# Token mixing with a chunked two-direction recurrence, then routed experts

A Trainium2 kernel in raw Bass, and a series of changes to it. Each change is traced through the code, then its result is given.

The printed `mixing` phase walks `KT` = 8 channel tiles; for each tile PE projects eight weight slots, builds 64-token chunk products, inverts them by a product series and runs a seven-step scan in both directions. ACT and DVE evacuate PSUM, Pool does side products, and SP is the queue that refills the single-buffered weight slots `zw`. While tile j is solved, `ahead(j + 1, n)` issues the 32 matmuls of the next tile's K and V projections into `K_BANK` (2) and `V_BANK` (7), banks that `state(1)` and `EPI` also use. Counting semaphores such as `z_mm`, `ssq_dn`, `s_dn` and `var_dn` order the engines, and `Steps` makes its engine wait for each instruction passed to it. Later phases project the result, route tokens and run the experts.

## The inputs

The reference program's inputs, by name, type and shape:

~~~text
x: float32 [1, 256, 1024]
c: float32 [1, 1024]
ctx: float32 [1, 256, 1024]
c_ctx: float32 [1024]
w_ada: float32 [1, 1024, 6144]
b_ada: float32 [1, 6144]
norm_pre_mix: float32 [1, 1024]
norm_post_mix: float32 [1, 1024]
norm_pre_ffn: float32 [1, 1024]
norm_post_ffn: float32 [1, 1024]
w_in: float32 [1, 1024, 8576]
mu_shift: float32 [1, 3456]
w0: float32 [1, 2, 1024]
w_decay_up: float32 [1, 2, 64, 1024]
a0: float32 [1, 2, 1024]
w_iclr_up: float32 [1, 2, 64, 1024]
k_k: float32 [1, 1024]
k_a: float32 [1, 1024]
r_k: float32 [1, 16, 64]
w_gate_up: float32 [1, 128, 1024]
ln_x_w: float32 [1, 1024]
ln_x_b: float32 [1, 1024]
conv_w: float32 [1, 3, 1024]
w_out: float32 [1, 1024, 1024]
w_router: float32 [1, 1024, 32]
b_router: float32 [1, 32]
w_exp_in: float32 [1, 32, 1024, 2048]
b_exp_in: float32 [1, 32, 2048]
w_exp_out: float32 [1, 32, 1024, 1024]
b_exp_out: float32 [1, 32, 1024]
~~~

## The kernel

This version passes the check below. Parts that the changes do not touch are left out, as marked.

~~~python
from contextlib import ExitStack, contextmanager
import numpy as np
import concourse.bass as bass
from concourse import mybir
F32 = mybir.dt.float32
F32R = mybir.dt.float32r
I32 = mybir.dt.int32
ALU = mybir.AluOpType
ACT = mybir.ActivationFunctionType
AX = mybir.AxisListType.X
P = 128
D = 1024
KT = D // P
NTOK = 256
T = 2 * NTOK
TT = NTOK // P
GRID_W = 64
C = 64
NC = T // C
NL = NC // 2
NE = 32
HALF = 64
EXTRA = 16
NJOB = NE + EXTRA
TOPK = 4
FF = D
LORA = 64
EPS = 1e-6
GN_EPS = 64e-5
BLK = 32
DECAY_C = -0.5 * float(np.exp(-0.5))
BIG = 1.0e6
K_OFF, V_OFF, DEC_OFF, ICL_OFF, R_OFF, GL_OFF = 0, 1024, 2048, 2176, 2304, 3328
GB_OFF, GC_OFF, XIN_OFF, GA_OFF, GBR_OFF = 3456, 4480, 5504, 6528, 7552
SHARED = [DEC_OFF, ICL_OFF, GL_OFF]
PER_TILE = [K_OFF, V_OFF, R_OFF, GA_OFF, GBR_OFF, GB_OFF, GC_OFF, XIN_OFF]
NSLOT = len(PER_TILE)
HOST_PAR = ["mu_k", "mu_v", "mu_r", "w0_0", "w0_1", "a0_0", "a0_1", "k_k", "k_a", "r_k", "ln_w", "ln_b",
            "cw0", "cw1", "cw2", "npm"]
DERIVED = ["hw0_0", "hw0_1", "ha0_0", "ha0_1", "hka", "omka", "hrk"]
MIX = ["om", "q0", "q1", "q2", "q3", "prev", "next"]
PAR = {n: i for i, n in enumerate(HOST_PAR + DERIVED + [f"{m}_{t}" for t in "kvr" for m in MIX])}
NHOST, NPAR = len(HOST_PAR), len(PAR)
CONST = {}
# ... lines 45 to 50 left out
NCONST = _n
def constants():
    out = np.zeros((P, NCONST), np.float32)
    def put(name, a):
        o, w = CONST[name]
        out[:, o:o + w] = a
# ... lines 57 to 83 left out
class Region:
    def __init__(self, tensor, start, end, more=None):
        self.tensor, self.at, self.end, self.more = tensor, start, end, more
    def take(self, *shape):
        n = int(np.prod(shape))
        if self.at + n > self.end and self.more is not None:
            return self.more.take(*shape)
        v = self.tensor[:, self.at:self.at + n]
        self.at += n
        assert self.at <= self.end, (self.at, self.end)
        if len(shape) == 2:
            v = v.rearrange("p (a b) -> p a b", b=shape[1])
        if len(shape) == 3:
            v = v.rearrange("p (a b c) -> p a b c", b=shape[1], c=shape[2])
        return v
@contextmanager
def phase_semaphores(nc):
    given = []
    def sem(name):
        given.append(nc.alloc_semaphore(name))
        return given[-1]
    yield sem
    nc.clear_and_free_semaphores(given)
    nc.all_engine_barrier()
class Steps:
    def __init__(self, eng, own):
        self.eng, self.own, self.count = eng, own, {}
    def __call__(self, ins, sem=None):
        sem = self.own if sem is None else sem
        self.count[sem.name] = self.count.get(sem.name, 0) + 1
        ins.then_inc(sem, 1)
        self.eng.wait_ge(sem, self.count[sem.name])
SLOTS = 12
RAW = 12
MIXED = 3
ARENA = 41 * 1024 + 768 - RAW * 2048
def build(nc, a):
    with ExitStack() as ctx:
        sb = lambda n, s, dt=F32: ctx.enter_context(nc.sbuf_tensor(n, s, dt))
# ... lines 123 to 125 left out
        MT = sb("MT", [P, KT, NTOK])
        modT = sb("modT", [P, 48, 2])
        npost = sb("npost", [P, 3, KT])
        PS = ctx.enter_context(nc.psum_tensor("PS", [P, 8, 512], F32))
        zw_loaded = [ctx.enter_context(nc.semaphore(f"zw_loaded{s}")) for s in range(NSLOT)]
        lu_loaded = ctx.enter_context(nc.semaphore("lu_loaded"))
# ... lines 132 to 135 left out
        bin_loaded = ctx.enter_context(nc.semaphore("bin_loaded"))
# ... lines 137 to 142 left out
        raw_in = [ctx.enter_context(nc.semaphore(f"raw_in{q}")) for q in range(RAW)]
        shared.update(raw=raw, raw_in=raw_in)
        with nc.sbuf_tensor("arena", [P, ARENA], F32) as arena:
# ... lines 146 to 151 left out
def adaln(nc, a, k, par, xl, modT, npost, raw, arena, PS, zw, hT, free, cst, zw_loaded, **_):
    with ExitStack() as ctx:
# ... lines 154 to 173 left out
        def tile_of(i):
            return xc[:, i, :] if i < TT else xl[:, i - TT, :]
# ... lines 176 to 190 left out
        def _(pool):
            pool.dma_start(cT, a["cT"]).then_inc(small_in, 16)
            pool.dma_start(par[:, 0:NHOST, :], a["par"]).then_inc(small_in, 16)
            pool.dma_start(bada, a["b_ada"]).then_inc(small_in, 16)
            pool.dma_start(npost[:, :, :], a["npost"]).then_inc(small_in, 16)
# ... lines 196 to 214 left out
        def _(pe):
            pe.wait_ge(consts_in, 16)
            for i in range(4):
                pe.wait_ge(xn_ready, i + 1)
                for kt in range(KT):
                    if kt % 4 == 0 and i > 0:
                        pe.wait_ge(xt_ev, 2 * (i - 1) + kt // 4 + 1)
                    ins = nc.tensor.transpose(PS[:, 4 + kt // 4, (kt % 4) * P:(kt % 4 + 1) * P],
# ... lines 223 to 294 left out
def mixing_weights(nc, step, k, out, mu):
    for q in range(4):
        nc.vector.tensor_scalar(out(f"q{q}"), mu, k("cls")[:, q:q + 1], None, ALU.mult)
    step(nc.vector.tensor_scalar(out("om"), mu, -1.0, 1.0, ALU.mult, ALU.add))
    nc.vector.tensor_tensor(out("prev"), out("q0"), out("q2"), ALU.add)
    step(nc.vector.tensor_tensor(out("next"), out("q1"), out("q3"), ALU.add))
# ... lines 301 to 319 left out
def mixing(nc, a, k, par, MT, raw, arena, PS, zw, hT, free, zw_loaded, lu_loaded, **_):
    with ExitStack() as ctx:
# ... lines 322 to 330 left out
        AL, BE, KA = ([r.take(NC, C) for d in (0, 1)] for _ in range(3))
        RH_two = [[r.take(NL, C) for d in (0, 1)] for b in (0, 1)]
        KK, KD = r.take(T), [r.take(T) for d in (0, 1)]
        PC_two = [r.take(2 * NC) for b in (0, 1)]
        AT, BT, KTK = ([r.take(NC, C) for d in (0, 1)] for _ in range(3))
        VT = r.take(NC, C)
        NF, NP = ([r.take(NC, C) for d in (0, 1)] for _ in range(2))
        EF2, KF2 = r.take(2 * NC, C), r.take(2 * NC, C)
        EF, KF = ([v[:, d * NC:(d + 1) * NC, :] for d in (0, 1)] for v in (EF2, KF2))
        RB, RK = ([r.take(NL, C) for d in (0, 1)] for _ in range(2))
        YY = [r.take(NC, C) for d in (0, 1)]
        SS = r.take(2, NC - 1, C)
        GAT, ZB, ZX = r.take(T), r.take(T), r.take(T)
        gy_two, cv_two = ([r.take(NTOK) for b in (0, 1)] for _ in range(2))
        ys, yc, yq, bo, cu, ct = (r.take(NTOK) for _ in range(6))
        root = r.take(1)
        chunks = lambda v: v.rearrange("p (c t) -> p c t", t=C)
        Q0P, Q0F = [chunks(v) for v in TW], [chunks(v) for v in TA]
        Q1P, Q1F = [chunks(v) for v in CUM], [chunks(v) for v in E2]
        WT, X, U2, UN2 = NF, NP, EF2, KF2
        U0, UN = EF, KF
        TP, ET = Q0P, Q0F
        mu_in, seq0 = sem("mu_in"), sem("dve_prelude")
        shared_mm, shared_om, shared_dn, lora_ready = (sem(n) for n in ("shared_mm", "shared_om", "shared_dn", "lora_ready"))
        names = ["z_mm", "omk_ev", "omv_ev", "omr_ev", "k_dn", "v_dn", "r_dn", "lora_mm", "tw_ev", "ta_ev", "sq_ev", "ssq_mm",
                 "ssq_dn", "nrm_ev", "kk_dn", "cum_dn", "e_ev", "gate_mm", "gat_ev", "zb_ev", "zx_ev", "feat_dn", "vt_mm", "vt_ev",
                 "bon_dn", "read_dn", "y_mm", "y_ev", "mean_mm", "yc_dn", "yq_ev", "var_mm", "var_dn", "std_ev", "bonus_dn",
                 "pool_seq", "conv_dn", "kd_dn", "rk_dn", "dve_seq", "act_seq", "y1_dn", "mt_dn", "u_mm", "un_dn", "s_mm", "s_dn"]
        JOBS = ["G1", "G2", "G3", "G4", "AT", "N2P", "N2F", "BT", "KT", "Y2", "N4P", "N4F", "Y4", "N8P", "N8F",
                "Y8", "N16P", "Y16", "TP", "X", "ET", "Y64", "WT", "U0"]
        names += [f"{j}_{w}" for j in JOBS for w in ("mm", "ev")]
        S = {n: sem("m_" + n) for n in names}
        order = [list(range(NC)), list(range(NL - 1, -1, -1)) + list(range(NC - 1, NL - 1, -1))]
        H = [slice(C * h, C * h + C) for h in (0, 1)]
        bank = {"c": (0, 1), "a": (3, 5), "b": (4, 6)}
        SHARED_BANK, K_BANK, V_BANK, R_BANK = (0, 1, 3), 2, 7, 1
        LORA_BANK, GATES, BC, XG = (3, 5, 4, 6), 3, 5, 4
        STATE_BANK, EPI = (0, 2), 7
        bk = lambda n, d: PS[:, bank[n][d], :].rearrange("p (c t) -> p c t", t=C)
        k2 = lambda n: k(n).unsqueeze(1).broadcast_to([P, NC, C])
        c_ = lambda j, n: par[:, PAR[n], j:j + 1]
        both = lambda c0, c1: slice(c0, NC + c1 + 1, NC + c1 - c0)
        state = lambda w: PS[:, STATE_BANK[w], 0:2 * C].rearrange("p (d t) -> p d t", t=C)
        block = ctx.enter_context(nc.Block())
# ... lines 375 to 392 left out
        def _(pool):
            step = Steps(pool, S["pool_seq"])
            tt, ts = nc.gpsimd.tensor_tensor, nc.gpsimd.tensor_scalar
            for j in range(KT):
                cv, gy = cv_two[j % 2], gy_two[j % 2]
                pool.wait_ge(S["k_dn"], j + 1)
                if j:
                    pool.wait_ge(S["bon_dn"], j)
                for d in (0, 1):
                    pool.wait_ge(S["ta_ev"], 2 * j + d + 1)
# ... lines 403 to 421 left out
        def _(act):
            A = nc.scalar.activation
            step = Steps(act, S["act_seq"])
            def mix(name, out, b, n, j):
                step(A(out, PS[:, b, 0:n], ACT.Copy, scale=c_(j, f"om_{name}")), S[f"om{name}_ev"])
            def square(j):
                act.wait_ge(S["k_dn"], j + 1)
                if j:
                    act.wait_ge(S["feat_dn"], 2 * j)
                step(A(KK, k_sh, ACT.Square, scale=c_(j, "k_k")), S["sq_ev"])
            def norm(j):
                act.wait_ge(S["ssq_dn"], j + 1)
                step(A(KK, KK, ACT.Sqrt), S["nrm_ev"])
            def features(j):
                act.wait_ge(S["z_mm"], NSLOT * j + 3)
                if j:
                    act.wait_ge(S["bon_dn"], j)
                mix("r", r_sh, R_BANK, NTOK, j)
                for d in (0, 1):
# ... lines 441 to 446 left out
                if j > 1:
                    act.wait_ge(S["bonus_dn"], j - 1)
                mix("v", v_two[j % 2], V_BANK, T, j)
                for d in (0, 1):
# ... lines 451 to 460 left out
                step(A(ZX, PS[:, XG, :], ACT.Copy), S["zx_ev"])
            for i, o in enumerate((twT, laT, sgT)):
                n = NTOK if i == 2 else T
                act.wait_ge(shared_mm, i + 1)
# ... lines 465 to 475 left out
            for j in range(KT):
                def halves(job, out, d, b):
                    act.wait_ge(S[f"{job}_mm"], (1 if job == "vt" else 2) * j + d + 1)
                    src = PS[:, b, :].rearrange("p (q n) -> p q n", n=P)
                    to = out.rearrange("p (q e) c -> p q e c", e=2)
                    for h in (0, 1):
                        for e in (0, 1):
                            ins = A(to[H[h], :, e, :], src[H[e], :, H[h]], ACT.Copy)
                            if (h, e) != (1, 1):
                                step(ins)
                    step(ins, S[f"{job}_ev"])
                def copy(job, out, d, b, scale=1.0):
                    act.wait_ge(S[f"{job}_mm"], 2 * j + d + 1)
                    step(A(out[d], bk(b, d), ACT.Copy, scale=scale), S[f"{job}_ev"])
                def spread(j):
                    act.wait_ge(S["yc_dn"], j + 1)
                    step(A(yq, yc, ACT.Square), S["yq_ev"])
                    act.wait_ge(S["var_dn"], j + 1)
                    step(A(yq, yq, ACT.Sqrt), S["std_ev"])
                halves("vt", VT, 0, bank["a"][0])
                if j:
                    spread(j - 1)
                for d in (0, 1):
                    halves("AT", AT[d], d, bank["a"][d])
# ... lines 500 to 506 left out
                for job, out, b in (("N4P", Q1P, "a"), ("N4F", Q1F, "b"), ("N8P", Q0P, "a"), ("N8F", Q0F, "b"),
                                    ("N16P", Q1P, "a"), ("TP", TP, "c"), ("X", X, "a"), ("ET", ET, "b"),
                                    ("WT", WT, "a")):
                    if job == "N8P" and j < KT - 1:
                        act.wait_ge(S["z_mm"], NSLOT * (j + 1) + 1)
                        act.wait_ge(S["kd_dn"], 2 * j + 2)
                        mix("k", k_sh, K_BANK, T, j + 1)
                    if job == "N16P" and j < KT - 1:
                        square(j + 1)
                    if job == "X" and j < KT - 1:
                        norm(j + 1)
                    for d in (0, 1):
# ... lines 519 to 523 left out
                step(A(root, k("ones")[:, 0:1], ACT.Sqrt))
                act.wait_ge(S["y_mm"], j + 1)
                step(A(ys, PS[:, EPI, 0:NTOK], ACT.Copy), S["y_ev"])
                if j == KT - 1:
                    spread(j)
        @block.tensor
        def _(pe):
            mm = nc.tensor.matmul
            def zblock(slot, out, t0, N, signal):
                for kt in range(KT):
                    ins = mm(out, zw[:, slot, kt, :], hT[:, kt, t0:t0 + N], start=kt == 0, stop=kt == KT - 1)
                ins.then_inc(signal, 1)
            def loaded(s, j):
                pe.wait_ge(zw_loaded[s], 16 * (j + (2 if s < 3 else 1)))
            def ahead(j, n):
                if j == KT:
                    return
                s, half, kt = n // (2 * KT), n // KT % 2, n % KT
                if n % (2 * KT) == 0:
                    loaded(s, j)
                    if s == 0 and j > 1:
                        pe.wait_ge(S["s_dn"], (NC - 1) * (j - 1))
                    if s == 1 and j > 1:
                        pe.wait_ge(S["var_dn"], j - 1)
                        pe.wait_ge(S["bonus_dn"], j - 1)
                cols = slice(half * NTOK, (half + 1) * NTOK)
                ins = mm(PS[:, (K_BANK, V_BANK)[s], cols], zw[:, s, kt, :], hT[:, kt, cols], start=kt == 0, stop=kt == KT - 1)
                if (kt, half) == (KT - 1, 1):
                    ins.then_inc(S["z_mm"], 1)
            def squares(j):
                pe.wait_ge(S["sq_ev"], j + 1)
                mm(PS[:, K_BANK, :], k("heads"), KK, start=True, stop=True).then_inc(S["ssq_mm"], 1)
            def receptance(j):
                loaded(2, j)
                if j:
                    pe.wait_ge(S["Y64_ev"], 2 * j)
                zblock(2, PS[:, R_BANK, 0:NTOK], NTOK, NTOK, S["z_mm"])
            def loras(j):
                pe.wait_ge(lu_loaded, 16 * (j + 1))
                if j:
                    pe.wait_ge(S["WT_ev"], 2 * j)
                    pe.wait_ge(S["U0_ev"], 2 * j)
                for i, src in enumerate((twT, laT)):
                    for d in (0, 1):
                        mm(PS[:, LORA_BANK[2 * i + d], :], lu[H[d], i, :], src[H[d], :], start=True, stop=True).then_inc(S["lora_mm"], 1)
            def fill(j, n):
                s, kt = 3 + n // KT, n % KT
                if kt == 0:
                    loaded(s, j)
                    if s in (3, 5):
                        pe.wait_ge(S["tw_ev"], 2 * j + (1 if s == 3 else 2))
                    if s == 7:
                        pe.wait_ge(S["ta_ev"], 2 * j + 1)
                b, half = ((GATES, 0), (GATES, 1), (BC, 0), (BC, 1), (XG, 0))[s - 3]
                ins = mm(PS[:, b, half * NTOK:(half + 1) * NTOK], zw[:, s, kt, :], hT[:, kt, NTOK:T], start=kt == 0, stop=kt == KT - 1)
                if kt == KT - 1:
                    ins.then_inc(S["z_mm"], 1)
                    if s == 7:
                        mm(PS[:, XG, NTOK:T], lu[:, 2, :], sgT, start=True, stop=True).then_inc(S["gate_mm"], 1)
            for s, (t0, N) in enumerate(((0, T), (0, T), (NTOK, NTOK))):
                pe.wait_ge(zw_loaded[s], 16)
                zblock(s, PS[:, SHARED_BANK[s], 0:N], t0, N, shared_mm)
            for n in range(4 * KT):
                ahead(0, n)
            pe.wait_ge(shared_dn, 3)
            receptance(0)
            pe.wait_ge(lora_ready, 2)
            loras(0)
            squares(0)
            for n in range(5 * KT):
                fill(0, n)
            RUNS = {"Y8": (16, 20), "TP": (20, 24), "Y64": (24, 28), "WT": (28, 32)}
            for j in range(KT):
                def run(start, end):
                    for n in range(start, end):
                        ahead(j + 1, n)
                def waits(d, *products):
                    for n in products:
                        pe.wait_ge(S[n], 2 * j + d + 1)
                def unit(job, b, d, lhsT, rhs):
                    out = bk(b, d)
                    for c in range(NC):
                        for h in (0, 1):
                            ins = mm(out[H[h], c, :], lhsT[H[h], c, :], rhs[H[h], c, :], start=True, stop=True)
                    ins.then_inc(S[f"{job}_mm"], 1)
                def turn(job, b, src):
                    for q in range(NC // 2):
                        ins = nc.tensor.transpose(PS[:, b, q * P:(q + 1) * P], src[:, 2 * q:2 * q + 2, :], k("ident"))
                    ins.then_inc(S[f"{job}_mm"], 1)
                def mean(j):
                    pe.wait_ge(S["y_ev"], j + 1)
                    mm(PS[:, EPI, NTOK:T], k("headmean"), ys, start=True, stop=True).then_inc(S["mean_mm"], 1)
                def var_and_bonus(j):
                    pe.wait_ge(S["yq_ev"], j + 1)
                    pe.wait_ge(S["yc_dn"], j + 1)
                    pe.wait_ge(S["bon_dn"], j + 1)
                    mm(PS[:, EPI, 0:NTOK], k("headmean"), yq, start=True, stop=True)
                    mm(PS[:, EPI, NTOK:T], k("heads"), bo, start=True, stop=True).then_inc(S["var_mm"], 1)
                RH = RH_two[j % 2]
                pe.wait_ge(S["v_dn"], j + 1)
                pe.wait_ge(S["gat_ev"], j + 1)
                turn("vt", bank["a"][0], chunks(v_two[j % 2]))
                pe.wait_ge(S["r_dn"], j + 1)
                for d in (0, 1):
                    waits(d, "feat_dn")
                    unit("G1", "c", d, BE[d], AL[d])
                run(0, 8)
                if j:
                    mean(j - 1)
                for d in (0, 1):
                    if d == 0:
                        pe.wait_ge(S["vt_ev"], j + 1)
                    else:
                        pe.wait_ge(S["zb_ev"], j + 1)
                    unit("G2", "a", d, AL[d], BE[d])
                for d in (0, 1):
                    if d == 0:
                        pe.wait_ge(S["zx_ev"], j + 1)
                    unit("G3", "b", d, KA[d], AL[d])
                for d in (0, 1):
                    waits(d, "G1_ev")
                    out = bk("c", d)
                    for c in range(NL):
                        for h in (0, 1):
                            mm(out[H[h], c, :], BE[d][H[h], NL + c, :], RH[d][H[h], c, :], start=True, stop=True)
                            ins = mm(out[H[h], NL + c, :], KA[d][H[h], NL + c, :], RH[d][H[h], c, :], start=True, stop=True)
                    ins.then_inc(S["G4_mm"], 1)
                run(8, 16)
                if j:
                    var_and_bonus(j - 1)
                for d in (0, 1):
                    waits(d, "G2_ev")
                    turn("AT", bank["a"][d], AL[d])
                for d in (0, 1):
                    waits(d, "G3_ev")
                    unit("N2P", "b", d, NF[d], NP[d])
                for d in (0, 1):
                    waits(d, "G4_ev")
                    unit("N2F", "c", d, NP[d], NF[d])
                for job, b, src, before in (("BT", "a", BE, "AT_ev"), ("KT", "b", KA, "N2P_ev")):
                    for d in (0, 1):
                        waits(d, before)
                        turn(job, bank[b][d], src[d])
                for job, b, lhsT, rhs, need in (
                    ("Y2", "c", Q0P, YY, ("N2F_ev", "y1_dn")),
                    ("N4P", "a", Q0F, Q0P, ("BT_ev",)),
                    ("N4F", "b", Q0P, Q0F, ("KT_ev",)),
                    ("Y4", "c", Q1P, YY, ("N4P_ev", "Y2_ev")),
                    ("N8P", "a", Q1F, Q1P, ("N4F_ev",)),
                    ("N8F", "b", Q1P, Q1F, ()),
                    ("Y8", "c", Q0P, YY, ("N8P_ev", "Y4_ev")),
                    ("N16P", "a", Q0F, Q0P, ("N8F_ev",)),
                    ("Y16", "b", Q1P, YY, ("N16P_ev", "Y8_ev")),
                    ("TP", "c", YY, None, ("Y16_ev",)),
                    ("X", "a", KF, [VT, VT], ()),
                    ("ET", "b", EF, TP, ("TP_ev",)),
                    ("Y64", "c", ET, YY, ("ET_ev",)),
                    ("WT", "a", AT, YY, ("Y64_ev", "X_ev")),
                    ("U0", "b", YY, X, ()),
                ):
                    if job in RUNS:
                        run(*RUNS[job])
                    if job == "TP" and j < KT - 1:
                        squares(j + 1)
                    for d in (0, 1):
                        waits(d, *need)
                        if rhs is None:
                            out = bk(b, d)
                            for c in range(NC):
                                for h in (0, 1):
                                    ins = mm(out[H[h], c, :], lhsT[d][H[h], c, :], k("ident")[H[h], H[h]], start=True, stop=True)
                            ins.then_inc(S[f"{job}_mm"], 1)
                        else:
                            unit(job, b, d, lhsT[d], rhs[d])
                def out_rows(n):
                    kt, i, half = n // 4, n // 2 % 2, n % 2
                    if n == 0:
                        pe.wait_ge(S["WT_ev"], 2 * KT)
                        pe.wait_ge(S["U0_ev"], 2 * KT)
                        pe.wait_ge(S["mt_dn"], KT - 1)
                    if n % 4 == 0:
                        loaded(kt, KT)
                    mm(PS[:, MIXED + 2 * i + half, :], MT[:, kt, i * P:(i + 1) * P],
                       zw[:, kt, 4 * half:4 * half + 4, :], start=kt == 0, stop=False, skip_group_check=True)
                def between(n, of):
                    if j < KT - 1:
                        for m in range(5 * KT * n // of, 5 * KT * (n + 1) // of):
                            fill(j + 1, m)
                    else:
                        for m in range(28 * n // of, 28 * (n + 1) // of):
                            out_rows(m)
                if j < KT - 1:
                    receptance(j + 1)
                    loras(j + 1)
                GAPS = 2 * NC - 2
                gap = 0
                for d in (0, 1):
                    waits(d, "WT_ev", "U0_ev")
                pe.wait_ge(S["Y64_ev"], 2 * j + 1)
                if j < KT - 1:
                    pe.wait_ge(S["ssq_dn"], j + 2)
                for i in range(NC):
                    if i > 0:
                        pe.wait_ge(S["s_dn"], (NC - 1) * j + i)
                        for d in (0, 1):
                            c = order[d][i]
                            for h in (0, 1):
                                ins = mm(state(0)[H[h], d, :], WT[d][H[h], c, :], SS[H[h], d, i - 1, :], start=True, stop=True)
                        ins.then_inc(S["u_mm"], 1)
                        between(gap, GAPS)
                        gap += 1
                    if i == NC - 1:
                        break
                    for d in (0, 1):
                        c = order[d][i]
                        for h in (0, 1):
                            out = state(1)[H[h], d, :]
                            if i > 0:
                                mm(out, k("ident")[H[h], H[h]], SS[H[h], d, i - 1, :], start=d == 0, stop=False, skip_group_check=True)
                            mm(out, KTK[d][H[h], c, :], VT[H[h], c, :], start=i == 0 and d == 0, stop=False, skip_group_check=True)
                    if i > 0:
                        pe.wait_ge(S["un_dn"], (NC - 1) * j + i)
# ... lines 746 to 753 left out
                if j < KT - 1:
                    pe.wait_ge(S["v_dn"], j + 2)
                pe.wait_ge(S["read_dn"], j + 1)
                pe.wait_ge(S["un_dn"], (NC - 1) * (j + 1))
                for c in range(NL):
                    for h in (0, 1):
# ... lines 760 to 764 left out
                        ins = mm(out, VT[H[h], NL + c, :], RK[0][H[h], c, :], start=False, stop=True)
                ins.then_inc(S["y_mm"], 1)
                if j == KT - 1:
                    mean(j)
                    var_and_bonus(j)
        @block.vector
        def _(dve):
# ... lines 772 to 778 left out
            prelude(tt(mx["next"], mx["q1"], mx["q3"], ALU.add))
            for i, o in enumerate((twT, laT, sgT)):
                n = NTOK if i == 2 else T
                dve.wait_ge(shared_om, i + 1)
# ... lines 783 to 785 left out
            def keys(j):
                dve.wait_ge(S["omk_ev"], j + 1)
                yield from qshift(nc, step, PS[:, K_BANK, :], k_sh, lambda m: c_(j, m + "_k"), S["k_dn"])
            def norms(j):
                dve.wait_ge(S["ssq_mm"], j + 1)
                step(ts(KK, PS[:, K_BANK, :], 1e-24, None, ALU.max), S["ssq_dn"])
                dve.wait_ge(S["nrm_ev"], j + 1)
                step(nc.vector.reciprocal(KK, KK))
                step(stt(out=KK, in0=k_sh, scalar=c_(j, "k_k"), in1=KK, op0=ALU.mult, op1=ALU.mult), S["kk_dn"])
            def features(j):
                RH, PC = RH_two[j % 2], PC_two[j % 2]
# ... lines 797 to 807 left out
                for d in (0, 1):
# ... lines 809 to 816 left out
                    yield
                    ahead, behind = (slice(1, C), slice(0, C - 1)) if d == 0 else (slice(0, C - 1), slice(1, C))
                    edge, last = (0, C - 1) if d == 0 else (C - 1, 0)
                    step(tt(AL[d][:, :, ahead], kk[:, :, ahead], e1[:, :, behind], ALU.mult))
                    yield
                    step(nc.vector.tensor_copy(AL[d][:, :, edge:edge + 1], kk[:, :, edge:edge + 1]))
# ... lines 823 to 829 left out
            def centre(j):
                dve.wait_ge(S["mean_mm"], j + 1)
                dve.wait_ge(S["y_ev"], j + 1)
                step(tt(yc, ys, PS[:, EPI, NTOK:T], ALU.subtract), S["yc_dn"])
            def spread(j):
                dve.wait_ge(S["var_mm"], j + 1)
                step(ts(yq, PS[:, EPI, 0:NTOK], GN_EPS, None, ALU.add), S["var_dn"])
                step(tt(bo, PS[:, EPI, NTOK:T], v_two[j % 2][:, NTOK:T], ALU.mult), S["bonus_dn"])
                step(ts(bo, bo, c_(j, "ln_b"), None, ALU.add))
            def merge(j):
                dve.wait_ge(S["std_ev"], j + 1)
                step(nc.vector.reciprocal(yq, yq))
                step(tt(yc, yc, yq, ALU.mult))
                step(stt(out=yc, in0=yc, scalar=c_(j, "ln_w"), in1=bo, op0=ALU.mult, op1=ALU.add))
                dve.wait_ge(S["conv_dn"], j + 1)
                step(tt(yc, yc, gy_two[j % 2], ALU.mult))
                step(tt(MT[:, j, :], yc, cv_two[j % 2], ALU.add), S["mt_dn"])
            for _ in keys(0):
                pass
            norms(0)
            for _ in features(0):
                pass
            for j in range(KT):
                PC = PC_two[j % 2]
                for d in (0, 1):
                    dve.wait_ge(S["G1_mm"], 2 * j + d + 1)
                    step(tt(NF[d], bk("c", d), k2(f"nF{d}"), ALU.mult))
                    step(tt(EF[d], bk("c", d), k2(f"eF{d}"), ALU.mult), S["G1_ev"])
                if j:
                    centre(j - 1)
                for d in (0, 1):
                    dve.wait_ge(S["G2_mm"], 2 * j + d + 1)
                    step(tt(NP[d], bk("a", d), k2(f"nP{d}"), ALU.mult), S["G2_ev"])
                for d in (0, 1):
                    dve.wait_ge(S["G3_mm"], 2 * j + d + 1)
                    step(tt(KF[d], bk("b", d), k2(f"sF{d}"), ALU.mult), S["G3_ev"])
                for d in (0, 1):
                    dve.wait_ge(S["G4_mm"], 2 * j + d + 1)
                    kl = k(f"iF{d}").unsqueeze(1).broadcast_to([P, NL, C])
                    step(tt(RB[d], bk("c", d)[:, 0:NL, :], kl, ALU.mult))
                    step(tt(RK[d], bk("c", d)[:, NL:NC, :], kl, ALU.mult), S["G4_ev"])
                if j:
                    spread(j - 1)
                for d in (0, 1):
                    for h in (0, 1):
                        eye = k("ident")[H[h], H[h]].unsqueeze(1).broadcast_to([C, NC, C])
                        step(tt(YY[d][H[h]], NF[d][H[h]], eye, ALU.add), S["y1_dn"] if h else None)
                if j:
                    merge(j - 1)
                for job, b in (("Y2", "c"), ("Y4", "c"), ("Y8", "c"), ("Y16", "b")):
                    for d in (0, 1):
                        dve.wait_ge(S[f"{job}_mm"], 2 * j + d + 1)
                        step(tt(YY[d], YY[d], bk(b, d), ALU.add), S[f"{job}_ev"])
                    if job == "Y2":
                        step(tt(RK[0], RK[0], RK[1], ALU.add), S["read_dn"])
                        step(tt(bo, KD[0][:, NTOK:T], KD[1][:, NTOK:T], ALU.add))
                        step(stt(out=bo, in0=bo, scalar=c_(j, "hrk"), in1=r_sh, op0=ALU.mult, op1=ALU.mult), S["bon_dn"])
                    if job == "Y4" and j < KT - 1:
                        for _ in keys(j + 1):
                            pass
                    if job == "Y16" and j < KT - 1:
                        norms(j + 1)
                for d in (0, 1):
# ... lines 893 to 895 left out
                def between(n):
                    for _ in range(n):
                        next(others, None)
                for i in range(NC):
# ... lines 900 to 906 left out
                    dve.wait_ge(S["s_mm"], (NC - 1) * j + i + 1)
                    step(tt(SS[:, :, i, :], state(1), PC[:, w].unsqueeze(2).broadcast_to([P, 2, C]), ALU.mult), S["s_dn"])
                    between(2)
                for _ in others:
                    pass
            centre(KT - 1)
            spread(KT - 1)
            merge(KT - 1)
NOSLOT = 1024.0
ROWS = (0, 1, 2, 7)
def project(nc, a, k, par, xl, MT, modT, npost, raw, raw_in, arena, PS, zw, cst, zw_loaded, table, jobs, count, bin_,
            bin_loaded, rowv, **_):
    with ExitStack() as ctx:
# ... lines 920 to 943 left out
        S = {n: sem("c_" + n) for n in names}
        block = ctx.enter_context(nc.Block())
        @block.sync
        def _(sp):
            sp.dma_start(wr, a["w_router"].rearrange("(q p) n -> p q n", p=P)).then_inc(S["in_small"], 16)
            sp.dma_start(br, a["b_router"].partition_broadcast(P)).then_inc(S["in_small"], 16)
            sp.dma_start(bout[0:NE, :], a["b_exp_out"]).then_inc(S["in_small"], 16)
            for h in range(2):
                sp.dma_start(bin_[h * NE:(h + 1) * NE, :, :], a["b_exp_in"][h]).then_inc(bin_loaded, 16)
            for s in range(SLOTS):
                sp.dma_start(raw[:, s, :], a["w_exp"][s]).then_inc(raw_in[s], 16)
        @block.tensor
        def _(pe):
# ... lines 957 to 984 left out
            mm(PS[:, 4, 0:NE], k("before"), sel[:, 0, :], start=True, stop=True)
            for n, (w0, w1) in enumerate((("ones", "before"), ("ones", "ones"))):
                if n == 0:
                    mm(PS[:, 4, NE:2 * NE], k(w0), sel[:, 0, :], start=True, stop=False)
# ... lines 989 to 1021 left out
        def _(act):
            A = nc.scalar.activation
# ... lines 1024 to 1144 left out
def experts(nc, a, k, xl, MT, raw, raw_in, PS, table, jobs, count, bin_, bin_loaded, rowv, **_):
    with ExitStack() as ctx:
        sem = ctx.enter_context(phase_semaphores(nc))
        sb = lambda n, s, dt=F32: ctx.enter_context(nc.sbuf_tensor(n, s, dt))[tuple(slice(None) for _ in s)]
# ... lines 1149 to 1157 left out
        names = ["cur_dn", "take_dn", "bsel_dn", "b_mm", "ga_mm", "hg_ev", "gate_dn", "gu_rd", "sig_ev", "up_dn", "act_dn",
                 "at_mm", "at_ev", "y_mm", "y_ev", "back_dn", "bt_mm", "bt_ev", "sc_mm", "cleared", "ss_ev", "ms_dn", "sd_ev",
                 "out_dn", "out_in", "dve_seq", "act_seq"]
        S = {n: sem("e_" + n) for n in names}
        H = [slice(HALF * h, HALF * h + HALF) for h in (0, 1)]
        GU, HG, TR = 4, 6, 7
        Y = HG
# ... lines 1165 to 1170 left out
            def fetch(e, s):
                src = a["w_exp"][bass.ds(e * SLOTS + s, 1)].rearrange("o p n -> p (o n)")
                sp.dma_start(raw[:, s, :], src).then_inc(raw_in[s], 16)
# ... lines 1174 to 1191 left out
        def _(pe):
            mm = nc.tensor.matmul
            n = load(pe)
            def gather():
                for kt in range(KT):
                    for i in range(TT):
                        ins = mm(PS[:, HG, kt * HALF:(kt + 1) * HALF], h2[:, i, kt * P:(kt + 1) * P], take[:, i, :],
                                 start=i == 0, stop=i == TT - 1)
                ins.then_inc(S["ga_mm"], 1)
            def bias():
                for g in range(2):
                    ins = mm(PS[:, GU + g, :], bsel, bin_[:, g, :], start=True, stop=False, skip_group_check=True)
                ins.then_inc(S["b_mm"], 1)
            def into(s):
                for g in range(2):
                    for h in range(2):
                        cols = slice(g * FF + h * 512, g * FF + (h + 1) * 512)
                        ins = mm(PS[H[h], GU + g, :], hgT[:, s, :], raw[:, s, cols], start=False, stop=s == KT - 1, skip_group_check=True)
                return ins.then_inc(w_used[s], 1)
            def scatter():
                for m in range(TT):
                    for h in range(2):
                        ins = mm(PS[:, 2 * m + h, :], backT[H[h], m, :], y[H[h], :], start=False, stop=True, skip_group_check=True)
                ins.then_inc(S["sc_mm"], 1)
# ... lines 1216 to 1225 left out
            with pe.Fori(0, n) as i:
# ... lines 1227 to 1229 left out
                pe.wait_ge(S["take_dn"], i + 2)
                pe.wait_ge(S["y_ev"], i + 1)
                gather()
                pe.wait_ge(S["bt_ev"], i + 1)
# ... lines 1234 to 1246 left out
                for q in range(4):
                    pe.wait_ge(raw_in[KT + q], i * 16 + 16)
                    for h in range(2):
                        for m in range(2):
                            cols = slice(h * D + m * 512, h * D + (m + 1) * 512)
                            ins = mm(PS[H[m], Y, :], aT[:, q, H[h]], raw[:, KT + q, cols], start=q == 0 and h == 0,
                                     stop=q == 3 and h == 1, skip_group_check=True)
                    ins.then_inc(w_used[KT + q], 1)
                pe.wait_ge(S["back_dn"], i + 1)
                for m in range(TT):
                    ins = nc.tensor.transpose(PS[:, TR, m * P:(m + 1) * P], back[:, m, :], k("ident"))
                ins.then_inc(S["bt_mm"], 1)
            pe.wait_ge(S["y_ev"], n + 1)
            pe.wait_ge(S["bt_ev"], n + 1)
            scatter()
        @block.scalar
        def _(act):
            A = nc.scalar.activation
            n = load(act)
            act.sem_inc(S["y_ev"], 1)
            act.sem_inc(S["bt_ev"], 1)
            def hg_copy(j):
                act.wait_ge(S["ga_mm"], j + 1)
                A(hgT, PS[:, HG, :].rearrange("p (q t) -> p q t", t=HALF), ACT.Copy).then_inc(S["hg_ev"], 1)
            act.wait_ge(S["cleared"], 1)
            hg_copy(0)
            with act.Fori(0, n) as i:
# ... lines 1274 to 1279 left out
                act.wait_ge(w_used[SLOTS - 1], i + 1)
                A(y, PS[:, Y, :], ACT.Copy).then_inc(S["y_ev"], 1)
                act.wait_ge(S["bt_mm"], i + 2)
                A(backT, PS[:, TR, 0:NTOK].rearrange("p (q t) -> p q t", t=P), ACT.Copy).then_inc(S["bt_ev"], 1)
# ... lines 1284 to 1294 left out
            def taken():
                for m in range(TT):
                    ins = ts(take[:, m, :], k("slots")[:, 0:HALF], cur[:, 0, m:m + 1], None, ALU.is_equal)
                ins.then_inc(S["take_dn"], 1)
            def bias_of():
                ts(bsel, k("halves")[0:2 * NE], cur[0:2 * NE, 0, 2 * TT:2 * TT + 1], None, ALU.mult).then_inc(S["bsel_dn"], 1)
# ... lines 1301 to 1369 left out
def kernel(**inputs):
# ... lines 1371 to 1376 left out
    for name, v in layouts(inputs).items():
        v = _np.ascontiguousarray(v)
        arrays[f"in_{name}"] = v
        args[name] = nc.dram_tensor(f"in_{name}", v.shape, _mybir.dt.from_np(v.dtype), kind="ExternalInput").ap()
    args["out"] = nc.dram_tensor("out_x", (NTOK, D), F32, kind="ExternalOutput").ap()
# ... lines 1382 to 1385 left out
~~~

## The check

Each version is built for the chip and then run in the instruction-level simulator with its race detector on. The run must end, and the outputs must be finite and agree with the reference within bounds. A version can fail by a data race (a PSUM bank conflict among them), a semaphore race, a deadlock, NaN or inf, wrong values, a read of memory that it has not written, or a refusal by the build. The simulator fills memory that was never written with NaN and refuses most reads of bytes that still belong to an earlier tile.

## Change 1, to the kernel above

~~~diff
--- before.py
+++ after.py
@@ -541,8 +541,8 @@
                 s, half, kt = n // (2 * KT), n // KT % 2, n % KT
                 if n % (2 * KT) == 0:
                     loaded(s, j)
-                    if s == 0 and j > 1:
-                        pe.wait_ge(S["s_dn"], (NC - 1) * (j - 1))
+                    if s == 0 and j:
+                        pe.wait_ge(S["ssq_dn"], j)
                     if s == 1 and j > 1:
                         pe.wait_ge(S["var_dn"], j - 1)
                         pe.wait_ge(S["bonus_dn"], j - 1)
@@ -592,11 +592,7 @@
             squares(0)
             for n in range(5 * KT):
                 fill(0, n)
-            RUNS = {"Y8": (16, 20), "TP": (20, 24), "Y64": (24, 28), "WT": (28, 32)}
             for j in range(KT):
-                def run(start, end):
-                    for n in range(start, end):
-                        ahead(j + 1, n)
                 def waits(d, *products):
                     for n in products:
                         pe.wait_ge(S[n], 2 * j + d + 1)
@@ -627,7 +623,7 @@
                 for d in (0, 1):
                     waits(d, "feat_dn")
                     unit("G1", "c", d, BE[d], AL[d])
-                run(0, 8)
+                    ahead(j + 1, d)
                 if j:
                     mean(j - 1)
                 for d in (0, 1):
@@ -636,10 +632,14 @@
                     else:
                         pe.wait_ge(S["zb_ev"], j + 1)
                     unit("G2", "a", d, AL[d], BE[d])
+                    ahead(j + 1, 2 + d)
+                if j:
+                    var_and_bonus(j - 1)
                 for d in (0, 1):
                     if d == 0:
                         pe.wait_ge(S["zx_ev"], j + 1)
                     unit("G3", "b", d, KA[d], AL[d])
+                    ahead(j + 1, 4 + d)
                 for d in (0, 1):
                     waits(d, "G1_ev")
                     out = bk("c", d)
@@ -648,23 +648,25 @@
                             mm(out[H[h], c, :], BE[d][H[h], NL + c, :], RH[d][H[h], c, :], start=True, stop=True)
                             ins = mm(out[H[h], NL + c, :], KA[d][H[h], NL + c, :], RH[d][H[h], c, :], start=True, stop=True)
                     ins.then_inc(S["G4_mm"], 1)
-                run(8, 16)
-                if j:
-                    var_and_bonus(j - 1)
+                    if d == 0:
+                        ahead(j + 1, 6)
                 for d in (0, 1):
                     waits(d, "G2_ev")
                     turn("AT", bank["a"][d], AL[d])
                 for d in (0, 1):
                     waits(d, "G3_ev")
                     unit("N2P", "b", d, NF[d], NP[d])
+                    ahead(j + 1, 7 + d)
                 for d in (0, 1):
                     waits(d, "G4_ev")
                     unit("N2F", "c", d, NP[d], NF[d])
+                    if d == 0:
+                        ahead(j + 1, 9)
                 for job, b, src, before in (("BT", "a", BE, "AT_ev"), ("KT", "b", KA, "N2P_ev")):
                     for d in (0, 1):
                         waits(d, before)
                         turn(job, bank[b][d], src[d])
-                for job, b, lhsT, rhs, need in (
+                for n, (job, b, lhsT, rhs, need) in enumerate((
                     ("Y2", "c", Q0P, YY, ("N2F_ev", "y1_dn")),
                     ("N4P", "a", Q0F, Q0P, ("BT_ev",)),
                     ("N4F", "b", Q0P, Q0F, ("KT_ev",)),
@@ -680,9 +682,7 @@
                     ("Y64", "c", ET, YY, ("ET_ev",)),
                     ("WT", "a", AT, YY, ("Y64_ev", "X_ev")),
                     ("U0", "b", YY, X, ()),
-                ):
-                    if job in RUNS:
-                        run(*RUNS[job])
+                )):
                     if job == "TP" and j < KT - 1:
                         squares(j + 1)
                     for d in (0, 1):
@@ -695,6 +695,9 @@
                             ins.then_inc(S[f"{job}_mm"], 1)
                         else:
                             unit(job, b, d, lhsT[d], rhs[d])
+                        m = 2 * n + d
+                        if m % 4 < 3 and 10 + m - m // 4 < 4 * KT:
+                            ahead(j + 1, 10 + m - m // 4)
                 def out_rows(n):
                     kt, i, half = n // 4, n // 2 % 2, n % 2
                     if n == 0:
@@ -860,6 +863,8 @@
                 for d in (0, 1):
                     dve.wait_ge(S["G2_mm"], 2 * j + d + 1)
                     step(tt(NP[d], bk("a", d), k2(f"nP{d}"), ALU.mult), S["G2_ev"])
+                if j:
+                    spread(j - 1)
                 for d in (0, 1):
                     dve.wait_ge(S["G3_mm"], 2 * j + d + 1)
                     step(tt(KF[d], bk("b", d), k2(f"sF{d}"), ALU.mult), S["G3_ev"])
@@ -868,8 +873,6 @@
                     kl = k(f"iF{d}").unsqueeze(1).broadcast_to([P, NL, C])
                     step(tt(RB[d], bk("c", d)[:, 0:NL, :], kl, ALU.mult))
                     step(tt(RK[d], bk("c", d)[:, NL:NC, :], kl, ALU.mult), S["G4_ev"])
-                if j:
-                    spread(j - 1)
                 for d in (0, 1):
                     for h in (0, 1):
                         eye = k("ident")[H[h], H[h]].unsqueeze(1).broadcast_to([C, NC, C])
~~~

The change issues the `ahead` matmuls singly between other PE products instead of in `run` batches, replaces the `s_dn` wait in `ahead` with one on `ssq_dn`, and moves `var_and_bonus` and DVE's `spread` earlier. Two things are to be checked: whether the last DVE read of `state(1)` precedes `ahead`'s first write to `K_BANK`, and whether the earlier `var_mm`/`var_dn` handshake on `EPI` can always complete.

`STATE_BANK = (0, 2)` and `K_BANK` is 2, so scan and K projection share a bank. `NC` is 8. In tile j's scan PE waits for `s_dn` of `(NC - 1) * j + i`, at i = 7 every DVE read of `state(1)` in that tile. PE passes this before it calls `ahead` in its tile j + 1. The new wait in `ahead(j, 0)`, which PE issues in its tile j - 1, is `ssq_dn` of j; it is met by `norms(j - 1)`, which DVE runs one tile earlier or before its loop.

The single calls give steps 0 to 9 once. In the job loop m = 0 to 28 without every fourth gives 10 to 31; m = 29 gives 32, which the test drops.

`mean(j - 1)` and `centre(j - 1)` both follow G1, and ACT enters `spread(j - 1)` after sending `vt_ev`, so `yc_dn` and `yq_ev` reach j without `var_and_bonus`. `bon_dn` reached j at the previous tile's Y2. PE therefore sends `var_mm` after G2, where DVE's moved `spread` waits for it. `var_dn` and `bonus_dn` follow, and step 16 waits for both before writing `V_BANK`, which is `EPI`'s bank 7.

Verdict: it passes the check.

Result: the version passed the check.

## Change 2, on top of change 1

~~~diff
--- before.py
+++ after.py
@@ -541,8 +541,8 @@
                 s, half, kt = n // (2 * KT), n // KT % 2, n % KT
                 if n % (2 * KT) == 0:
                     loaded(s, j)
-                    if s == 0 and j:
-                        pe.wait_ge(S["ssq_dn"], j)
+                    if s == 0 and j > 1:
+                        pe.wait_ge(S["s_dn"], (NC - 1) * (j - 1))
                     if s == 1 and j > 1:
                         pe.wait_ge(S["var_dn"], j - 1)
                         pe.wait_ge(S["bonus_dn"], j - 1)
@@ -656,7 +656,6 @@
                 for d in (0, 1):
                     waits(d, "G3_ev")
                     unit("N2P", "b", d, NF[d], NP[d])
-                    ahead(j + 1, 7 + d)
                 for d in (0, 1):
                     waits(d, "G4_ev")
                     unit("N2F", "c", d, NP[d], NF[d])
~~~

The change makes `ahead` wait on `s_dn` for `j > 1` in place of `ssq_dn`, and removes the `ahead(j + 1, 7 + d)` call after the `N2P` units. Two things are to be checked: whether `norms` and the scan have finished reading bank 2 before `ahead` writes `K_BANK`, and whether the remaining calls issue every `kt` of both halves with its `start` and `stop` flags.

`ahead(j, 0)` runs in PE's tile j - 1. In tile j - 2 PE waited for `ssq_dn` of j, sent by the bank 2 read in `norms(j - 1)`, and at i = 7 for `s_dn` of 7(j - 1), the scan's last read of `state(1)`. For j = 1 no scan has run, and G1's `feat_dn` wait covers DVE's `features(0)`, which follows `norms(0)`. The reads of bank 2 are finished in time.

The calls left issue steps 0 to 6, 9, and 10 to 31. Step 7 is kt = 7 of the first half, with its `stop`; step 8 is kt = 0 of the second half, with its `start`. Neither is issued. Step 9 is thus the second half's first matmul, and its `start` is false. By the Trainium skill's PSUM page, step 0 cleared the written bits of the whole bank, so step 9 overwrites columns 256 to 511.

Each half then sums 7 of 8 products and lacks 128 of 1024 contraction terms. Step 15 still raises `z_mm`, so ACT's `mix("k", ...)` reads a wrong K for tiles 1 to 7.

Verdict: it gives wrong values.

Result: the version gave wrong values.

~~~text
output 0 (1, 256, 1024): relative error 4.509e-01 (under 2e-2 is asked for); farthest at (0, 20, 682): 14.20163631439209 for -7.034663200378418
~~~

## Change 3, to the kernel above

~~~diff
--- before.py
+++ after.py
@@ -664,7 +664,7 @@
                     for d in (0, 1):
                         waits(d, before)
                         turn(job, bank[b][d], src[d])
-                for job, b, lhsT, rhs, need in (
+                for n, (job, b, lhsT, rhs, need) in enumerate((
                     ("Y2", "c", Q0P, YY, ("N2F_ev", "y1_dn")),
                     ("N4P", "a", Q0F, Q0P, ("BT_ev",)),
                     ("N4F", "b", Q0P, Q0F, ("KT_ev",)),
@@ -680,9 +680,7 @@
                     ("Y64", "c", ET, YY, ("ET_ev",)),
                     ("WT", "a", AT, YY, ("Y64_ev", "X_ev")),
                     ("U0", "b", YY, X, ()),
-                ):
-                    if job in RUNS:
-                        run(*RUNS[job])
+                )):
                     if job == "TP" and j < KT - 1:
                         squares(j + 1)
                     for d in (0, 1):
~~~

The change wraps the PE job list in `enumerate` and removes the `run(*RUNS[job])` calls from its loop, leaving `run(0, 8)` and `run(8, 16)` in place. Two things are to be checked: whether steps 16 to 31 of `ahead(j + 1, n)` are still issued, so that `V_BANK` receives its projection, and whether `z_mm` still reaches every count that other engines wait for.

Steps 16 to 31 have s = n // 16 = 1, the V projection. Only `run(0, 8)` and `run(8, 16)` remain in the tile loop, and the `n` from `enumerate` feeds no `ahead` call. `V_BANK` gets no projection for tiles 1 to 7, and the `z_mm` increment of step 31 is lost with it.

The prologue leaves `z_mm` at 8. In PE's tile 0, step 15 makes it 9 and `receptance(1)` makes it 10. ACT's `features(1)` opens with a wait for `NSLOT * j + 3` = 11. PE's next increment is at `fill(1, 7)`, but `fill(1, 0)` first waits for `tw_ev` of 3, tile 1's first lora evacuation. That is ScalarE work of `features(1)`, behind its wait for 11. ACT waits for PE's `z_mm`, PE waits for ACT's `tw_ev`, and neither moves.

The totals also forbid an end: 8 for tile 0 and 7 for each of seven tiles give 57, while `features(7)` asks for 59.

Verdict: it deadlocks.

Result: the version deadlocked.

~~~text
DeadlockException: Deadlock detected!
simulate(): machine quiescent with 45 timeline(s) still parked — deadlock:
  core 0 I-10976: parked on SemWait { wait: SyncWait { sync_type: semaphore, id: 136, ant_name: Some("m_tw_ev"), wait_mode: sem_ge_imm, wait_value: Some(3), wait_reg: None }, receive_overhead_ns: 7 }
  core 0 I-10978: parked on DeviceAcquire { device: Engine { engine: DVE, component: WAIT_STAGE }, role: OTHER, parts: DeviceParts { mask: 65535, mode: 0 } }
  core 0 I-10980: parked on DeviceAcquire { device: Engine { engine: DVE, component: WAIT_STAGE }, role: OTHER, parts: DeviceParts { mask: 65535, mode: 0 } }
  core 0 I-1151: parked on SemWait { wait: SyncWait { sync_type: semaphore, id: 128, ant_name: Some("m_z_mm"), wait_mode: sem_ge_imm, wait_value: Some(11), wait_reg: None }, receive_overhead_ns: 4 }
[cut]
~~~

## Change 4, on top of change 1

~~~diff
--- before.py
+++ after.py
@@ -541,8 +541,8 @@
                 s, half, kt = n // (2 * KT), n // KT % 2, n % KT
                 if n % (2 * KT) == 0:
                     loaded(s, j)
-                    if s == 0 and j:
-                        pe.wait_ge(S["ssq_dn"], j)
+                    if s == 0 and j > 1:
+                        pe.wait_ge(S["s_dn"], (NC - 1) * (j - 1))
                     if s == 1 and j > 1:
                         pe.wait_ge(S["var_dn"], j - 1)
                         pe.wait_ge(S["bonus_dn"], j - 1)
~~~

The change replaces the `ssq_dn` wait at the first `K_BANK` step of `ahead` with a wait on `s_dn` that applies only for `j > 1`. Two things are to be checked: whether the read of `K_BANK` in `norms(j - 1)` is ordered before `ahead(j, 0)` overwrites it, and whether the `s_dn` count covers the last DVE read of `state(1)` and is always reachable.

`norms` attaches `ssq_dn` to the instruction that reads `PS[:, K_BANK, :]`, so `norms(j - 1)` brings the count to j. `ahead(j, 0)` is issued in PE's tile j - 1. For j of 2 or more, PE's tile j - 2 executed `pe.wait_ge(S["ssq_dn"], j + 2)` before its scan, which in that tile asks for exactly j. For j = 1, `ahead(1, 0)` follows G1's first unit, whose `feat_dn` wait covers the `AL[0]` that DVE writes in `features(0)`. DVE calls that after `norms(0)`, whose `step` calls wait for completion. The read is ordered first in both cases.

`state(1)` is also bank 2, and `NC` is 8, so each tile's scan has seven `s_dn`. `ahead(j, 0)` asks for 7(j - 1), all scans through tile j - 2. PE's scan of tile j - 2, at i = 7, already waited for 7(j - 2) + 7, the same number. The wait covers the last DVE read and is satisfied on arrival. For j = 1 no scan has yet run, so there is no such read to cover.

Verdict: it passes the check.

Result: the version passed the check.

## Change 5, to the kernel above

~~~diff
--- before.py
+++ after.py
@@ -695,6 +695,9 @@
                             ins.then_inc(S[f"{job}_mm"], 1)
                         else:
                             unit(job, b, d, lhsT[d], rhs[d])
+                        m = 2 * n + d
+                        if m % 4 < 3 and 10 + m - m // 4 < 4 * KT:
+                            ahead(j + 1, 10 + m - m // 4)
                 def out_rows(n):
                     kt, i, half = n // 4, n // 2 % 2, n % 2
                     if n == 0:
@@ -720,8 +723,6 @@
                 for d in (0, 1):
                     waits(d, "WT_ev", "U0_ev")
                 pe.wait_ge(S["Y64_ev"], 2 * j + 1)
-                if j < KT - 1:
-                    pe.wait_ge(S["ssq_dn"], j + 2)
                 for i in range(NC):
                     if i > 0:
                         pe.wait_ge(S["s_dn"], (NC - 1) * j + i)
~~~

The change adds a conditional `ahead` call, indexed from `n` and `d`, after each product in the PE job loop, and removes the `ssq_dn` wait before the scan. Two things are to be checked: whether the value `n` holds there leaves every `ahead(j + 1, ...)` step issued exactly once, and whether the `K_BANK` read in `norms(j + 1)` is ordered before the first `state(1)` matmul.

The job loop unpacks `job, b, lhsT, rhs, need` and binds no `n`; `run`, `waits`, `out_rows` and `between` each have an `n` of their own. The PE function's `n` comes from `for n in range(5 * KT)`, which leaves 39. So m is 78 for d = 0 and 79 for d = 1. 78 % 4 is 2, but 10 + 78 - 19 = 69 is not under 32; 79 % 4 is 3. The added call is never made, and `run(0, 8)`, `run(8, 16)` and the four `RUNS` ranges issue steps 0 to 31 once, in order.

`norms(j + 1)` reads `K_BANK` in the instruction that brings `ssq_dn` to j + 2. ACT's `norm(j + 1)` waits for that count before copying X, and WT stands after X in ACT's list. ScalarE's queue is strict FIFO by the Trainium skill's PSUM page, so tile j's `WT_ev` follows the DVE read. PE passes `waits(d, "WT_ev", "U0_ev")` for both d before the scan's first matmul into `state(1)`, bank 2. The read is ordered before that write without the removed wait.

Verdict: it passes the check.

Result: the version passed the check.
